# A change to a kernel

A Trainium2 kernel in Tile for eight cores. Each change is traced through the code before it is run; then its result is given, and at the end why.

## The inputs

From the reference program:

~~~python
D_MODEL = 1024
BATCH = 1
SEQ = 512
DEPTH = 1
DA_HEADS = 8
DA_HEAD_DIM = 64
DA_V_DIM = 2 * DA_HEAD_DIM
DA_QK = DA_HEADS * 2 * DA_HEAD_DIM
DA_WIDTH = DA_HEADS * DA_V_DIM
DN_HEADS = 8
DN_KEY_DIM = 128
DN_VAL_DIM = 128
DN_QK = DN_HEADS * DN_KEY_DIM
DN_WIDTH = DN_HEADS * DN_VAL_DIM
DN_CONV = 4
DN_CHUNK = 64
MEM_LEN = 256
CA_HEADS = 4
CA_HEAD_DIM = 256
CA_WIDTH = CA_HEADS * CA_HEAD_DIM
N_BRANCH = 3
BRANCH_WIDTH = 1024
D_FF = 4 * D_MODEL
REL_BUCKETS = 32
REL_MAX_EXACT = 16
REL_MAX_DIST = 128
Q_BLOCK = 128
EPS = 1e-6
IN_SPLITS = (DA_QK, DA_QK, DA_WIDTH,
             DN_QK, DN_QK, DN_WIDTH, DN_WIDTH,
             DN_HEADS, DN_HEADS,
             CA_WIDTH,
             N_BRANCH * D_MODEL)
IN_WIDTH = sum(IN_SPLITS)
SPLIT_IDX = tuple(int(i) for i in np.cumsum(IN_SPLITS)[:-1])
kernel_name = "hybrid_diffattn_gdn_memxattn_gated_merge"
_drawn_inputs = setup_float32
def setup_float32(seed: int = 0) -> dict:
    key = jax.random.key(0)
    ks = jax.random.split(key, 24)
    nrm = jax.random.normal
    f32 = jnp.float32
    return {
        "x": nrm(ks[0], (BATCH, SEQ, D_MODEL), f32),
        "mem": nrm(ks[1], (BATCH, MEM_LEN, D_MODEL), f32),
        "rel_bias": 0.5 * nrm(ks[2], (REL_BUCKETS, DA_HEADS), f32),
        "w_in": nrm(ks[3], (DEPTH, D_MODEL, IN_WIDTH), f32) * D_MODEL ** -0.5,
        "conv_w": nrm(ks[4], (DEPTH, DN_CONV, 2 * DN_QK + DN_WIDTH), f32) * DN_CONV ** -0.5,
        "dn_a_log": jnp.log(jax.random.uniform(ks[5], (DEPTH, DN_HEADS), f32, 1.0, 16.0)),
        "dn_dt_bias": 0.1 * nrm(ks[6], (DEPTH, DN_HEADS), f32),
        "dn_norm_g": 1.0 + 0.1 * nrm(ks[7], (DEPTH, DN_VAL_DIM), f32),
        "da_lambda": 0.1 * nrm(ks[8], (DEPTH, 4, DA_HEAD_DIM), f32),
        "da_subln_g": 1.0 + 0.1 * nrm(ks[9], (DEPTH, DA_V_DIM), f32),
        "mem_norm_g": 1.0 + 0.1 * nrm(ks[10], (DEPTH, D_MODEL), f32),
        "w_mem_kv": nrm(ks[11], (DEPTH, D_MODEL, 2 * CA_WIDTH), f32) * D_MODEL ** -0.5,
        "w_branch": nrm(ks[12], (DEPTH, N_BRANCH, BRANCH_WIDTH, D_MODEL), f32) * BRANCH_WIDTH ** -0.5,
        "w_out": nrm(ks[13], (DEPTH, D_MODEL, D_MODEL), f32) * D_MODEL ** -0.5,
        "ln_mix_pre": 1.0 + 0.1 * nrm(ks[14], (DEPTH, D_MODEL), f32),
        "ln_mix_post": 1.0 + 0.1 * nrm(ks[15], (DEPTH, D_MODEL), f32),
        "ln_ff_pre": 1.0 + 0.1 * nrm(ks[16], (DEPTH, D_MODEL), f32),
        "ln_ff_post": 1.0 + 0.1 * nrm(ks[17], (DEPTH, D_MODEL), f32),
        "w_ff1": nrm(ks[18], (DEPTH, D_MODEL, D_FF), f32) * D_MODEL ** -0.5,
        "w_ff2": nrm(ks[19], (DEPTH, D_FF, D_MODEL), f32) * D_FF ** -0.5,
    }
def setup_float32(seed=0):
    import zlib
    import numpy as np
    out = dict(_drawn_inputs(seed))
    spreads = {}
    factors = {'dn_dt_bias': 36.675,
     'mem_norm_g': 4.746,
     'dn_a_log': 3.177,
     'dn_norm_g': 4.55,
     'da_subln_g': 2.768}
    for name, (base, spread) in spreads.items():
        noise = np.random.default_rng([zlib.crc32(name.encode()), seed]).standard_normal(out[name].shape)
        drawn = base * np.exp(spread * noise) if base else spread * noise
        out[name] = __import__('jax').numpy.asarray(drawn.astype(out[name].dtype))
    for name, factor in factors.items():
        out[name] = (out[name] * factor).astype(out[name].dtype)
    return out
def setup_inputs():
    return {k: jnp.asarray(v).astype(jnp.bfloat16) for k, v in setup_float32(0).items()}
~~~

## The kernel

This version passes the check below. Parts that the changes do not touch are left out, as marked.

~~~python
import math
from contextlib import ExitStack
import numpy as np
import ml_dtypes
import concourse.bass as bass
from concourse import mybir
F32 = mybir.dt.float32
BF = mybir.dt.bfloat16
AF = mybir.ActivationFunctionType
OP = mybir.AluOpType
AX = mybir.AxisListType
ALL8 = ("core_a", "core_b", "hbm")
GROUP = [list(range(8))]
EPS = 1e-6
START_WARM = 40
WARM = 52
NEG = -1e30
SYNC = mybir.DependencyInfo(mybir.DependencyClass.Sync, mybir.DependencyReason.DATA)
LEVELS = (1, 2, 4, 8, 16, 32, 64)
def input_shard_spec():
    return {
        "rel_bias": (None, ALL8),
        "dn_a_log": (None, ALL8),
        "dn_dt_bias": (None, ALL8),
        "w_ff1": (None, None, ALL8),
    }
def _bucket_of(dist):
    d = np.maximum(dist, 1).astype(np.float32)
    large = 16 + (np.log(d / np.float32(16)) / np.float32(np.log(8.0)) * np.float32(16)).astype(np.int32)
    large = np.minimum(large, 31)
    return np.where(dist < 16, dist, large)
def _consts():
    bf = ml_dtypes.bfloat16
    ident = np.eye(128, dtype=np.float32)
# ... lines 35 to 55 left out
def kernel(tc, ins, outs):
    nc = tc.nc
    V, S, G, PE, SP = nc.vector, nc.scalar, nc.gpsimd, nc.tensor, nc.sync
# ... lines 59 to 65 left out
    with ExitStack() as ctx:
        wp = ctx.enter_context(tc.tile_pool(name="wp", bufs=1))
        tp = ctx.enter_context(tc.tile_pool(name="tp", bufs=2))
        PSUM = bass.MemoryType.PSUM
        ps = ctx.enter_context(tc.tile_pool(name="ps", bufs=1, space=PSUM))
        p1 = ExitStack()
        sb = p1.enter_context(tc.tile_pool(name="sb", bufs=1))
        def W(shape, name, dt=BF, tag=None):
            return wp.tile(shape, dt, name=name, tag=tag or name)
        def B(shape, name, dt=BF):
            return sb.tile(shape, dt, name=name, tag=name)
        cnt = [0]
        def T(shape, name, dt=F32, bufs=2):
            cnt[0] += 1
            return tp.tile(shape, dt, name=f"{name}_{cnt[0]}", tag=name, bufs=bufs)
        NB = {"pd": 3, "pa": 2, "pw": 1, "pc": 1, "pg": 1}
        def P(shape, dt=F32, tag="pd"):
            cnt[0] += 1
            return ps.tile(shape, dt, name=f"{tag}_{cnt[0]}", tag=tag, bufs=NB[tag])
        ident = W([128, 128], "ident")
        S.dma_start(out=ident[:], in_=ident_d[:, :])
        rows_a = W([8, 128], "rows_a")
        S.dma_start(out=rows_a[:, :], in_=ins["ln_mix_pre"][0].rearrange("(k p) -> k p", p=128))
# ... lines 89 to 92 left out
        w_in = ins["w_in"][0].rearrange("(k p) n -> p k n", p=128)
        def load_cols(name, off, tag, n=128, mult=128):
            t = W([128, 8, n], name, tag=tag)
            SP.dma_start(out=t[:], in_=w_in[:, :, bass.ds(pid * mult + off, n)])
            return t
# ... lines 98 to 108 left out
        G.dma_start(out=oh[:], in_=oh_d[:, :])
        rel33 = W([33, 1], "rel33")
        V.memset(rel33[32:33, :], 1.0)
        G.dma_start(out=rel33[0:32, :], in_=ins["rel_bias"][:, :])
        G.dma_start(out=rows[0:8, :], in_=ins["mem_norm_g"][0].rearrange("(k p) -> k p", p=128))
        G.dma_start(out=rows[8:16, :], in_=ins["ln_ff_pre"][0].rearrange("(k p) -> k p", p=128))
        G.dma_start(out=rows[16:17, :], in_=ins["da_subln_g"][:, :])
        G.dma_start(out=rows[17:18, :], in_=ins["dn_norm_g"][:, :])
        G.dma_start(out=rows[30:38, :], in_=ins["ln_mix_post"][0].rearrange("(k p) -> k p", p=128))
        G.dma_start(out=rows[38:46, :], in_=ins["ln_ff_post"][0].rearrange("(k p) -> k p", p=128))
        alog = B([128, 1], "alog")
        G.dma_start(out=alog[:], in_=ins["dn_a_log"][0].partition_broadcast(128))
        dtb = B([128, 1], "dtb")
        G.dma_start(out=dtb[:], in_=ins["dn_dt_bias"][0].partition_broadcast(128))
        upper = B([128, 128], "upper", F32)
        G.dma_start(out=upper[:], in_=upper_d[:, :])
        pack = W([128, 10 * 128], "pack")
        G.dma_start(out=pack[:], in_=pack_d[:, :])
        lamv = W([128, 256], "lamv")
        G.dma_start(out=lamv[:], in_=ins["da_lambda"][0].flatten().partition_broadcast(128))
# ... lines 129 to 144 left out
        wbr = ins["w_branch"][0].rearrange("i (k p) n -> i p k n", p=128)
        w_br = [None, None, None]
        ts = [W([128, 2, 1024], f"w_bra{k}", tag=f"b{k}") for k in range(4)]
        for k in range(4):
# ... lines 149 to 155 left out
        for k in range(8):
            t = W([128, 1024], f"w_brb{k}", tag=f"s{4 + k}")
            SP.dma_start(out=t[:], in_=wbr[1, :, k, :])
            w_br[1].append(t[:])
        w_out = W([128, 8, 1024], "w_out")
        w_ov = ins["w_out"][0].rearrange("(k p) n -> p k n", p=128)
# ... lines 162 to 167 left out
        S.preload_act_table_set("natural_log_exp_and_others")
        def warm(after, n):
            with tc.issue_after(after.ins):
                for _ in range(n):
                    PE.matmul(warm_ps[0][:, 0:128], lhsT=onesb[:], rhs=onesb[:], start=True, stop=True)
        mhalf = W([128, 8], "mhalf", F32)
        V.memset(mhalf[:], -0.5)
        epsb = W([128, 3], "epsb", F32)
        V.memset(epsb[:, 2:3], math.log(EPS))
        V.memset(epsb[:, 0:1], EPS)
        V.memset(epsb[:, 1:2], 4 * EPS)
        ones32 = B([128, 128], "ones32", F32)
        V.memset(ones32[:], 1.0)
        onesb = W([128, 128], "onesb")
        V.memset(onesb[:], 1.0)
        warm_ps = [P([128, 512], tag="pc")]
        for _ in range(START_WARM):
            PE.matmul(warm_ps[0][:, 0:128], lhsT=onesb[:], rhs=onesb[:], start=True, stop=True)
        def rsqrt(out, in_, scale, eps, n, tag="rsq_d"):
            t = T([128, 8], tag)
            V.tensor_scalar(out=t[:, 0:n], in0=in_, scalar1=float(scale), scalar2=float(eps), op0=OP.mult, op1=OP.add)
            return G.tensor_tensor(out=out, in0=t[:, 0:n], in1=mhalf[:, 0:n], op=OP.pow)
        def rsqrt_act(out, in_, scale, bias):
            S.activation(out=out, in_=in_, func=AF.Ln, scale=float(scale), bias=bias)
            return S.activation(out=out, in_=out, func=AF.Exp, scale=-0.5)
        pca_ps = P([128, 8], BF, tag="pa")
        PE.transpose(pca_ps[:, :], rows_a[:, :], ident[0:8, 0:8])
        pca = W([128, 8], "pca", F32)
        V.tensor_copy(out=pca[:], in_=pca_ps[:, :])
        ssx = W([128, 4], "ssx", F32)
        rx = W([128, 4], "rx", F32)
        xn = x_sb
        xT = [W([128, 512], f"xT{k}") for k in range(8)]
        trs = [P([128, 2, 512], BF, tag="pd" if k < 3 else "pg") for k in range(4)]
        for t in range(4):
            junk = T([128, 1024], "junk", BF)
            if t % 2 == 0:
                S.activation(out=junk[:], in_=x_sb[t][:], func=AF.Square, accum_out=ssx[:, t:t + 1])
            else:
                V.scalar_tensor_tensor(out=junk[:], in0=x_sb[t][:], scalar=1.0, in1=x_sb[t][:], op0=OP.mult,
                                       op1=OP.mult, accum_out=ssx[:, t:t + 1])
            rsqrt_act(rx[:, t:t + 1], ssx[:, t:t + 1], 1.0 / 1024, epsb[:, 0:1])
            V.tensor_scalar(out=xn[t][:], in0=x_sb[t][:], scalar1=rx[:, t:t + 1], scalar2=None, op0=OP.mult)
            for k in range(8):
                PE.transpose(trs[k // 2][:, k % 2, t * 128:(t + 1) * 128], xn[t][:, k * 128:(k + 1) * 128], ident[:])
        urow = W([1, 640], "urow")
        pr = P([128, 512], tag="pw")
        PE.matmul(pr[0:1, :], lhsT=rel33[:], rhs=oh[:, 0:512], start=True, stop=True)
        S.activation(out=urow[:, 0:512], in_=pr[0:1, :], func=AF.Copy)
        pr = P([128, 128], tag="pa")
        PE.matmul(pr[0:1, :], lhsT=rel33[:], rhs=oh[:, 512:640], start=True, stop=True)
        S.activation(out=urow[:, 512:640], in_=pr[0:1, :], func=AF.Copy)
        R = W([128, 512], "R")
        ua = urow[:]
        toep = bass.AP(tensor=ua.tensor, offset=ua.offset, ap=[[ua.ap[0][0], 1], [1, 128], [1, 512]])
        G.dma_start(out=R[:], in_=toep)
        for k in range(8):
            if k % 2 == 0:
                vx = V.tensor_scalar(out=xT[k][:], in0=trs[k // 2][:, 0, :], scalar1=pca[:, k:k + 1], scalar2=None,
                                     op0=OP.mult)
            else:
                sx = S.activation(out=xT[k][:], in_=trs[k // 2][:, 1, :], func=AF.Copy, scale=pca[:, k:k + 1])
        def proj(w, lo=0, tag="pg", inst=False):
            p = P([128, 512], tag=tag)
            for k in range(8):
                i = PE.matmul(p[:], lhsT=w[:, k, lo:lo + 128], rhs=xT[k][:], start=k == 0, stop=k == 7)
            return (p, i) if inst else p
        late_start = ExitStack()
        late_start.enter_context(tc.issue_after(vx.ins))
        late_start.enter_context(tc.issue_after(sx.ins))
        pcb_ps = P([128, 64], BF, tag="pa")
        PE.transpose(pcb_ps[:, 0:46], rows[:, :], ident[0:46, 0:46])
        pcb = W([128, 46], "pcb", F32)
        V.tensor_copy(out=pcb[:], in_=pcb_ps[:, 0:46])
        V.tensor_copy(out=wtm[:, :, 256:257], in_=wba[:, :, bass.ds(pidv, 1)])
        V.tensor_copy(out=wtm[:, :, 257:258], in_=wba[:, :, bass.ds(pidv + 8, 1)])
# ... lines 244 to 254 left out
        S.activation(out=xc[0][:, 3:515], in_=p[:], func=AF.Copy)
# ... lines 256 to 265 left out
        V.tensor_scalar(out=ba[:, 1, :], in0=ba[:, 1, :], scalar1=dtb[:, 0:1], scalar2=None, op0=OP.add)
        absba = B([128, 8], "absba", F32)
        baf = ba[:].rearrange("p a b -> p (a b)")
        V.scalar_tensor_tensor(out=absba[:], in0=baf, scalar=-1.0, in1=baf, op0=OP.mult, op1=OP.max)
        ealog = B([128, 1], "ealog", F32)
        S.activation(out=ealog[:], in_=alog[:], func=AF.Exp)
        eba = B([128, 8], "eba", F32)
        S.activation(out=eba[:], in_=absba[:], func=AF.Exp, scale=-1.0)
        lnba = B([128, 8], "lnba", F32)
        lni = S.activation(out=lnba[:], in_=eba[:], func=AF.Ln, bias=1.0)
        with tc.issue_after(lni.ins):
            S.preload_act_table_set("exp_and_others")
        lnb = B([128, 4], "lnb", F32)
        V.scalar_tensor_tensor(out=lnb[:], in0=ba[:, 0, :], scalar=0.0, in1=lnba[:, 0:4], op0=OP.min, op1=OP.subtract)
        g = B([128, 4], "g", F32)
        V.scalar_tensor_tensor(out=g[:], in0=ba[:, 1, :], scalar=0.0, in1=lnba[:, 4:8], op0=OP.max, op1=OP.add)
        V.tensor_scalar(out=g[:], in0=g[:], scalar1=ealog[:, 0:1], scalar2=-1.0, op0=OP.mult, op1=OP.mult)
        late_start.close()
        p, pqi = proj(w_q, tag="pd", inst=True)
        vz = S.activation(out=xc[1][:, 3:515], in_=p[:], func=AF.Copy)
        gp = P([128, 16])
        PE.matmul(gp[:, 0:4], lhsT=upper[:], rhs=g[:], start=True, stop=True)
        PE.matmul(gp[:, 4:8], lhsT=ones32[:], rhs=g[:], start=True, stop=True)
        gcl = B([128, 8], "gcl", F32)
        V.tensor_copy(out=gcl[:], in_=gp[:, 0:8])
        gcol, glast = gcl[:, 0:4], gcl[:, 4:8]
        sc_in = B([128, 16], "sc_in", F32)
        V.tensor_copy(out=sc_in[:, 0:8], in_=gcl[:])
        V.tensor_tensor(out=sc_in[:, 8:12], in0=glast, in1=gcol, op=OP.subtract)
        V.tensor_tensor(out=sc_in[:, 12:16], in0=gcol, in1=lnb[:], op=OP.add)
        sce = B([128, 20], "sce", F32)
        S.activation(out=sce[:, 0:16], in_=sc_in[:], func=AF.Exp)
        S.activation(out=sce[:, 16:20], in_=lnb[:], func=AF.Exp)
        e_g, e_last, e_tail, e_bg, beta = (sce[:, 4 * i:4 * i + 4] for i in range(5))
        ngcol = B([128, 4], "ngcol", F32)
        V.tensor_scalar(out=ngcol[:], in0=gcol, scalar1=-1.0, scalar2=None, op0=OP.mult)
        gbc = B([128, 4, 128], "gbc", F32)
        G.tensor_copy(out=gbc[:], in_=g[:].unsqueeze(2).to_broadcast([128, 4, 128]))
# ... lines 304 to 307 left out
        gl = B([128, 4, 128], "gl", F32)
        V.tensor_tensor(out=gl[:], in0=gr[:], in1=mask_l.unsqueeze(1).to_broadcast([128, 4, 128]), op=OP.add)
        V.tensor_tensor(out=ga[:], in0=gr[:], in1=mask_a.unsqueeze(1).to_broadcast([128, 4, 128]), op=OP.add)
        e1, e3 = ga, gl
        def bc(a):
            return a.unsqueeze(2).to_broadcast([128, 4, 128])
        hi = []
        def conv(s):
            p = P([128, 4, 128])
            for t in range(4):
                for j in range(4):
                    PE.matmul(p[:, t, :], lhsT=xc[s][:, t * 128 + j:t * 128 + j + 128], rhs=dg[s][:, j, :],
                              start=j == 0, stop=j == 3)
            th = T([128, 4, 128], "th")
            S.activation(out=th[:], in_=p[:], func=AF.Tanh, scale=0.5)
            h = B([128, 4, 128], f"h{s}")
            hi.append(V.scalar_tensor_tensor(out=h[:], in0=th[:], scalar=1.0, in1=p[:], op0=OP.add, op1=OP.mult))
            return h
        rqk = B([128, 2, 4], "rqk", F32)
        ssqk = B([128, 2, 4], "ssqk", F32)
        def l2hat(h, i):
            sqt = T([128, 4, 128], "sqt", bufs=1)
            if i == 0:
                V.tensor_tensor(out=sqt[:], in0=h[:], in1=h[:], op=OP.mult)
                V.tensor_reduce(out=ssqk[:, i, :], in_=sqt[:], axis=AX.X, op=OP.add)
            else:
                for c in range(4):
                    S.activation(out=sqt[:, c, :], in_=h[:, c, :], func=AF.Square, accum_out=ssqk[:, i, c:c + 1])
            pw = rsqrt(rqk[:, i, :], ssqk[:, i, :], 1.0 if i == 0 else 128.0, 4 * EPS if i == 0 else 512 * EPS, 4)
            return pw
        def hat(h, i):
            ht = B([128, 4, 128], f"hat{i}")
            V.tensor_tensor(out=ht[:], in0=h[:], in1=bc(rqk[:, i, :]), op=OP.mult)
            return ht
        def tr4(src, name, eng):
            p = P([128, 4, 128], BF)
            for c in range(4):
                PE.transpose(p[:, c, :], src[:, c, :], ident[:])
            o = B([128, 4, 128], name)
            if eng == 0:
                V.tensor_copy(out=o[:], in_=p[:])
            else:
                S.activation(out=o[:], in_=p[:], func=AF.Copy)
            return o
        hk = conv(0)
        for c in range(4):
            S.activation(out=e3[:, c, :], in_=gl[:, c, :], func=AF.Exp, scale=-1.0, bias=sc_in[:, 12 + c:13 + c])
        l2hat(hk, 0)
        khat = hat(hk, 0)
        p = proj(w_v, tag="pg")
        S.activation(out=xc[2][:, 3:515], in_=p[:], func=AF.Copy)
        hq = conv(1)
        pw = l2hat(hq, 1)
        ssm = W([128, 2], "ssm", F32)
        rm = W([128, 2], "rm", F32)
        mn = mem_sb
        for t in range(2):
            junk = T([128, 1024], "junk", BF)
            S.activation(out=junk[:], in_=mem_sb[t][:], func=AF.Square, accum_out=ssm[:, t:t + 1])
        rsqrt(rm[:], ssm[:], 1.0 / 1024, EPS, 2, "rsq_m")
        kT = tr4(khat, "kT", 0)
        p = P([128, 4, 128])
# ... lines 370 to 372 left out
        V.scalar_tensor_tensor(out=negL[:], in0=p[:], scalar=-1.0, in1=e3[:], op0=OP.mult, op1=OP.mult)
        xi = []
        XX = [B([128, 2, 2, 128], f"XX{h}") for h in range(2)]
        def x_init():
            idb = ident[:].unsqueeze(1).to_broadcast([128, 2, 128])
            for hh in range(2):
                p = P([128, 2, 128])
                for c in range(2):
                    PE.matmul(p[:, c, :], lhsT=nls[0][:, hh * 2 + c, :], rhs=ident[:], start=True, stop=True)
                V.tensor_tensor(out=XX[hh][:, 0], in0=p[:], in1=idb, op=OP.add)
                xi.append(V.tensor_tensor(out=XX[hh][:, 1], in0=nls[0][:, hh * 2:hh * 2 + 2, :], in1=idb, op=OP.add))
        nls = []
        for li in range(len(LEVELS)):
            t = B([128, 4, 128], f"nl{li}")
            with tc.issue_after(pw.ins):
                nli = (V if li < 3 else G).tensor_tensor(out=t[:], in0=negL[:],
                                                         in1=lvm[li].unsqueeze(1).to_broadcast([128, 4, 128]), op=OP.mult)
            if li == 1:
                x_init()
            nls.append(t)
        def part(ap, s, odd):
            return ap.rearrange("p c (b two s) -> p (c b) two s", two=2, s=s)[:, :, odd, :]
        def level(li):
            s = LEVELS[li]
            nb = 64 // s
# ... lines 398 to 422 left out
        V.tensor_scalar(out=nbg[:], in0=e_bg, scalar1=-1.0, scalar2=None, op0=OP.mult)
        hb = B([128, 4], "hb", F32)
        V.tensor_scalar(out=hb[:], in0=beta, scalar1=0.5, scalar2=None, op0=OP.mult)
# ... lines 426 to 431 left out
        G.tensor_tensor(out=qd[:], in0=qhat[:], in1=bc(e_g), op=OP.mult)
        vk = B([128, 4, 256], "vk")
        with tc.issue_after(nli.ins):
            G.tensor_tensor(out=vk[:, :, 128:256], in0=khat[:], in1=bc(nbg[:]), op=OP.mult)
            G.tensor_tensor(out=vk[:, :, 0:128], in0=hv[:], in1=bc(hb[:]), op=OP.mult)
        kt = B([128, 4, 128], "kt")
        with tc.issue_after(nli.ins):
            G.tensor_tensor(out=kt[:], in0=khat[:], in1=bc(e_tail), op=OP.mult)
        qT = tr4(qhat, "qT", 1)
# ... lines 441 to 444 left out
        V.tensor_tensor(out=aT[:], in0=p[:], in1=e1[:], op=OP.mult)
# ... lines 446 to 448 left out
        thz = T([128, 4, 128], "th")
        S.activation(out=thz[:], in_=zf[:], func=AF.Tanh, scale=0.5)
        sz = B([128, 4, 128], "sz", F32)
        G.tensor_tensor(out=thz[:], in0=thz[:], in1=zf[:], op=OP.mult)
        G.tensor_tensor(out=sz[:], in0=thz[:], in1=zf[:], op=OP.add)
        level(6)
        last_act = []
        gth = [W([128, 512], f"gth{i}") for i in range(3)]
        def gate(i, tag):
            p = proj(w_g[i], tag=tag)
            last_act.append(S.activation(out=gth[i][:], in_=p[:], func=AF.Tanh, scale=0.5))
        uw = B([128, 4, 256], "uw")
        for hh in range(2):
# ... lines 462 to 464 left out
            if hh == 0:
                V.tensor_copy(out=uw[:, 0:2, :], in_=p[:])
            else:
                S.activation(out=uw[:, 2:4, :], in_=p[:], func=AF.Copy)
        sbf = [B([128, 128], f"sbf{c}") for c in range(3)]
        sf = B([128, 128], "sf", F32)
        sp0 = P([128, 128])
        PE.matmul(sp0[:], lhsT=kt[:, 0, :], rhs=uw[:, 0, 0:128], start=True, stop=True)
        V.tensor_copy(out=sbf[0][:], in_=sp0[:])
        V.tensor_copy(out=sf[:], in_=sp0[:])
# ... lines 475 to 477 left out
        amT = B([128, 2, 128], "amT")
        S.activation(out=amT[:], in_=am[:], func=AF.Copy)
        for c in (1, 2):
            p = P([128, 128])
            PE.matmul(p[:], lhsT=kt[:, c, :], rhs=uw[:, c, 0:128], start=True, stop=False)
            PE.matmul(p[:], lhsT=amT[:, c - 1, :], rhs=sbf[c - 1][:], start=False, stop=True)
            V.scalar_tensor_tensor(out=sbf[c][:], in0=sf[:], scalar=e_last[:, c:c + 1], in1=p[:], op0=OP.mult, op1=OP.add)
            if c < 2:
                V.scalar_tensor_tensor(out=sf[:], in0=sf[:], scalar=e_last[:, c:c + 1], in1=p[:], op0=OP.mult, op1=OP.add)
        gate(0, "pg")
        qe = P([128, 3, 128])
        for c in (1, 2, 3):
            PE.matmul(qe[:, c - 1, :], lhsT=uw[:, c, 128:256], rhs=aT[:, c, :], start=True, stop=True)
        qeT = B([128, 3, 128], "qeT")
        V.tensor_tensor(out=qeT[:], in0=qe[:], in1=qdT[:, 1:4, :], op=OP.add)
        ybT = W([128, 512], "ybT")
        sso = W([128, 4], "sso", F32)
        ro = B([128, 4], "ro", F32)
        gdn = B([128, 1], "gdn", F32)
        V.tensor_scalar(out=gdn[:], in0=pcb[:, 17:18], scalar1=0.5, scalar2=None, op0=OP.mult)
        po = P([128, 4, 128])
        for c in range(4):
            PE.matmul(po[:, c, :], lhsT=aT[:, c, :], rhs=uw[:, c, 0:128], start=True, stop=c == 0)
            if c > 0:
                PE.matmul(po[:, c, :], lhsT=qeT[:, c - 1, :], rhs=sbf[c - 1][:], start=False, stop=True)
        for c in range(4):
            jk = T([128, 128], "jk", BF)
            S.activation(out=jk[:], in_=po[:, c, :], func=AF.Square, accum_out=sso[:, c:c + 1])
        oz32 = T([128, 4, 128], "sqt", bufs=1)
        V.tensor_tensor(out=oz32[:], in0=po[:], in1=sz[:], op=OP.mult)
        rsqrt(ro[:], sso[:], 1.0 / 128, EPS, 4)
        oz = sb.tile([128, 4, 128], BF, name="oz", tag="hat1")
        V.tensor_tensor(out=oz[:], in0=oz32[:], in1=bc(ro[:]), op=OP.mult)
        gate(1, "pd")
        pt = P([128, 4, 128], BF)
        for c in range(4):
            PE.transpose(pt[:, c, :], oz[:, c, :], ident[:])
        S.activation(out=ybT[:], in_=pt[:].rearrange("p a b -> p (a b)"), func=AF.Copy, scale=gdn[:, 0:1])
        p1.close()
        late = ctx.enter_context(tc.tile_pool(name="late", bufs=1, reuse_waits="tile"))
        late_tiles = [late.tile([128, 2, 1024], BF, name=f"w2e{i}", tag=f"w2e{i}") for i in range(8)]
        ordered = tc.issue_after(hi[1].ins)
        ordered.__enter__()
        lam_t = T([128, 128], "lam_t", bufs=1)
        lam_s = W([128, 2], "lam_s", F32)
        V.tensor_tensor(out=lam_t[:].rearrange("p (a b) -> p a b", a=2),
                        in0=lamv[:].rearrange("p (a c b) -> p a c b", a=2, c=2)[:, :, 0, :],
                        in1=lamv[:].rearrange("p (a c b) -> p a c b", a=2, c=2)[:, :, 1, :], op=OP.mult)
        V.tensor_reduce(out=lam_s[:], in_=lam_t[:].rearrange("p (a b) -> p a b", a=2), axis=AX.X, op=OP.add)
        lam_e = W([128, 2], "lam_e", F32)
        S.activation(out=lam_e[:], in_=lam_s[:], func=AF.Exp)
        lam_neg = W([128, 1], "lam_neg", F32)
        V.scalar_tensor_tensor(out=lam_neg[:], in0=lam_e[:, 1:2], scalar=-0.2, in1=lam_e[:, 0:1], op0=OP.add,
                               op1=OP.subtract)
        ordered.__exit__(None, None, None)
        qz = W([128, 2, 512], "qz")
        V.memset(qz[:], 0.0)
        p = proj(w_daq, tag="pa")
        S.activation(out=qz[0:64, 0, :], in_=p[0:64, :], func=AF.Copy)
        S.activation(out=qz[64:128, 1, :], in_=p[64:128, :], func=AF.Copy)
        kda = W([128, 512], "kda")
        p = proj(w_dak, tag="pa")
        S.activation(out=kda[:], in_=p[:], func=AF.Copy)
        yaT = W([128, 512], "yaT")
        gsub = W([128, 1], "gsub", F32)
        V.tensor_scalar(out=gsub[:], in0=pcb[:, 16:17], scalar1=0.8, scalar2=None, op0=OP.mult)
        ssa = W([128, 4], "ssa", F32)
        ra = W([128, 4], "ra", F32)
        for qb in (3, 2, 1, 0):
            kc = (qb + 1) * 128
            pps, sms = [], []
            for m in range(2):
                sp_ = P([128, 512], tag="pa")
                PE.matmul(sp_[:, 0:kc], lhsT=qz[:, m, qb * 128:(qb + 1) * 128], rhs=kda[:, 0:kc], start=True, stop=False)
                lo = max(kc - 256, 0)
                PE.matmul(sp_[:, lo:kc], lhsT=anti, rhs=R[:, 512 - kc + lo:512], start=False, stop=True)
                mx = T([128, 1], f"mx{m}")
                V.tensor_reduce(out=mx[:], in_=sp_[:, 0:kc], axis=AX.X, op=OP.max)
                V.tensor_scalar(out=mx[:], in0=mx[:], scalar1=-0.125, scalar2=None, op0=OP.mult)
                pp = T([128, 512], f"pp{m}", BF)
                sm = T([128, 1], f"sm{m}")
                last_act.append(S.activation(out=pp[:, 0:kc], in_=sp_[:, 0:kc], func=AF.Exp, scale=0.125, bias=mx[:],
                                             accum_out=sm[:]))
                pps.append(pp)
                sms.append(sm)
            c1 = T([128, 1], "c1")
            V.reciprocal(out=c1[:], in_=sms[1][:])
            V.scalar_tensor_tensor(out=c1[:], in0=c1[:], scalar=lam_neg[:, 0:1], in1=sms[0][:], op0=OP.mult, op1=OP.mult)
            z2 = T([128, 1], "z2")
            V.scalar_tensor_tensor(out=z2[:], in0=sms[0][:], scalar=EPS, in1=sms[0][:], op0=OP.mult, op1=OP.mult)
            ww = T([128, 512], "ww", BF)
            V.scalar_tensor_tensor(out=ww[:, 0:kc], in0=pps[1][:, 0:kc], scalar=c1[:], in1=pps[0][:, 0:kc], op0=OP.mult,
                                   op1=OP.add)
            work = P([128, 512], tag="pw")
            pt = work[:, 0:256].bitcast(BF)
            for kb in range(qb + 1):
                PE.transpose(pt[:, kb * 128:(kb + 1) * 128], ww[:, kb * 128:(kb + 1) * 128], ident[:])
            wTd = T([128, 512], "wTd", BF)
            V.tensor_copy(out=wTd[:, 0:kc], in_=pt[:, 0:kc])
            po = work[:, 256:384]
            for kb in range(qb + 1):
                PE.matmul(po, lhsT=wTd[:, kb * 128:(kb + 1) * 128], rhs=vda[:, kb, :], start=kb == 0, stop=kb == qb)
            jk = T([128, 128], "jka", BF)
            S.activation(out=jk[:], in_=po, func=AF.Square, accum_out=ssa[:, qb:qb + 1])
            V.scalar_tensor_tensor(out=z2[:], in0=ssa[:, qb:qb + 1], scalar=1.0 / 128, in1=z2[:], op0=OP.mult, op1=OP.add)
            G.tensor_tensor(out=ra[:, qb:qb + 1], in0=z2[:], in1=mhalf[:, 0:1], op=OP.pow)
            on = T([128, 128], "on", BF)
            V.tensor_scalar(out=on[:], in0=po, scalar1=ra[:, qb:qb + 1], scalar2=None, op0=OP.mult)
            pt = work[:, 384:448].bitcast(BF)
            PE.transpose(pt, on[:], ident[:])
            yai = S.activation(out=yaT[:, qb * 128:(qb + 1) * 128], in_=pt, func=AF.Copy, scale=gsub[:, 0:1])
        for t in range(2):
            V.tensor_scalar(out=mn[t][:], in0=mem_sb[t][:], scalar1=rm[:, t:t + 1], scalar2=None, op0=OP.mult)
        mT = W([128, 8, 256], "mT", tag="q3")
        for kk in range(2):
            tr = P([128, 4, 256], BF, tag="pc")
            for j in range(4):
                for t in range(2):
                    k = kk * 4 + j
                    PE.transpose(tr[:, j, t * 128:(t + 1) * 128], mn[t][:, k * 128:(k + 1) * 128], ident[:])
            for j in range(4):
                k = kk * 4 + j
                S.activation(out=mT[:, k, :], in_=tr[:, j, :], func=AF.Copy, scale=pcb[:, k:k + 1])
        mkT = W([128, 2, 256], "mkT")
        p = P([128, 2, 256], tag="pc")
        for j in range(2):
            for k in range(8):
                PE.matmul(p[:, j, :], lhsT=w_mk[:, k, j * 128:(j + 1) * 128], rhs=mT[:, k, :], start=k == 0, stop=k == 7)
        S.activation(out=mkT[:], in_=p[:], func=AF.Copy)
        mv = W([128, 2, 128], "mv")
        p = P([128, 2, 128], tag="pc")
        for j in range(2):
            for k in range(8):
                PE.matmul(p[:, j, :], lhsT=mT[:, k, j * 128:(j + 1) * 128], rhs=w_mv[:, k, :], start=k == 0, stop=k == 7)
        S.activation(out=mv[:], in_=p[:], func=AF.Copy)
        cqT = [W([128, 512], f"cqT{j}") for j in range(2)]
        for j in range(2):
            p = proj(w_cq, j * 128)
            S.activation(out=cqT[j][:], in_=p[:], func=AF.Copy)
        pn = W([128, 4, 256], "pn")
        for tt in range(2):
            p = P([128, 2, 256], tag="pc" if tt == 0 else "pd")
            for j in range(2):
                t = tt * 2 + j
                for kd in range(2):
                    PE.matmul(p[:, j, :], lhsT=cqT[kd][:, t * 128:(t + 1) * 128], rhs=mkT[:, kd, :], start=kd == 0,
                              stop=kd == 1)
            mx = T([128, 2], "mxc")
            V.tensor_reduce(out=mx[:], in_=p[:], axis=AX.X, op=OP.max)
            V.tensor_scalar(out=mx[:], in0=mx[:], scalar1=-0.0625, scalar2=None, op0=OP.mult)
            sm = T([128, 2], "smc")
            pc = T([128, 2, 256], "pc", BF, bufs=1)
            for j in range(2):
                last_act.append(S.activation(out=pc[:, j, :], in_=p[:, j, :], func=AF.Exp, scale=0.0625,
                                             bias=mx[:, j:j + 1], accum_out=sm[:, j:j + 1]))
            V.reciprocal(out=sm[:], in_=sm[:])
            for j in range(2):
                V.tensor_scalar(out=pn[:, tt * 2 + j, :], in0=pc[:, j, :], scalar1=sm[:, j:j + 1], scalar2=None, op0=OP.mult)
        gate(2, "pg")
        pt = P([128, 2, 512], BF, tag="pc")
        for mb in range(2):
            for t in range(4):
                PE.transpose(pt[:, mb, t * 128:(t + 1) * 128], pn[:, t, mb * 128:(mb + 1) * 128], ident[:])
        pcT = W([128, 2, 512], "pcT")
        V.tensor_copy(out=pcT[:, 0], in_=pt[:, 0])
        S.activation(out=pcT[:, 1], in_=pt[:, 1], func=AF.Copy)
        p = P([128, 512], tag="pc")
        for mb in range(2):
            PE.matmul(p[:], lhsT=mv[:, mb, :], rhs=pcT[:, mb, :], start=mb == 0, stop=mb == 1)
        ycT = W([128, 512], "ycT")
        yci = S.activation(out=ycT[:], in_=p[:], func=AF.Copy)
        w1 = [W([128, 512], f"w1_{k}", tag=f"xT{k}") for k in range(8)]
        w2 = [late_tiles[0:4], late_tiles[4:8], [W([128, 2, 1024], f"w2b{k}", tag=f"b{k}") for k in range(4)],
              [W([128, 2, 1024], f"w2q{k}", tag=f"q{k}") for k in range(4)]]
        w2v = ins["w_ff2"][0].rearrange("(r m p) n -> m p r n", p=128, m=4)
        w1v = ins["w_ff1"][0].rearrange("(k p) n -> k p n", p=128)
        paced = []
        def load_w2(i, after=None, js=range(4)):
            for j in js:
                d = SP.dma_start(out=w2[i][j][:], in_=w2v[i, :, 2 * j:2 * j + 2, :])
                first = paced[-2] if len(paced) > 1 else None
                for one in (first, after):
                    if one is not None:
                        tc.add_manual_dep(d.ins, one.ins.name, SYNC, reason="pace of the weight loads")
                paced.append(d)
        load_w2(0)
        load_w2(1, js=(0,))
        grv = [W([128, 8, 64], f"grv{i}") for i in range(3)]
        yrv = [W([128, 8, 64], f"yrv{i}") for i in range(3)]
        mix = W([128, 8, 64], "mix", tag="gth0")
        def exchange(pairs, stream=None):
            with tc.collective(replica_groups=GROUP, shared_outs=[dst[:] for _, dst in pairs], sems=len(pairs),
                               stream=stream) as cc:
                for i, (src, dst) in enumerate(pairs):
                    cc.remote_dma_broadcast_einops(dst[:], src[:].rearrange("p (s f) -> p s f", s=8),
                                                   remote_sem=cc.sems[i], rearrange="R p S f -> S p R f")
                for i, (src, dst) in enumerate(pairs):
                    cc.wait_inc(cc.sems[i], 16, acquire=[dst[:]])
        acc = [None]
        def branch(i):
            p = P([128, 8, 64], tag="pd")
            for oc in range(8):
                for k in range(8):
                    mi = PE.matmul(p[:, oc, :], lhsT=w_br[i][k][:, oc * 128:(oc + 1) * 128], rhs=yrv[i][:, k, :],
                                   start=k == 0, stop=k == 7)
                    if i == 2 and oc == 0 and k == 0:
                        load_w2(1, mi, (1, 2, 3))
                        for kk in range(8):
                            d = SP.dma_start(out=w1[kk][:], in_=w1v[kk])
                            tc.add_manual_dep(d.ins, mi.ins.name, SYNC, reason="weights after the exchange")
            t = W([128, 8, 64], f"mixt{i}", F32, tag=("pn", "xr", "pcT")[i])
            mxi = V.scalar_tensor_tensor(out=t[:], in0=grv[i][:], scalar=1.0, in1=p[:], op0=OP.add, op1=OP.mult)
            if acc[0] is None:
                acc[0] = t
            elif i == 2:
                V.tensor_tensor(out=acc[0][:], in0=acc[0][:], in1=t[:], op=OP.add)
            else:
                V.tensor_tensor(out=mix[:], in0=acc[0][:], in1=t[:], op=OP.add)
            return mxi
        exchange([(gth[0], grv[0]), (ybT, yrv[1]), (gth[1], grv[1]), (gth[2], grv[2])])
        branch(1)
        exchange([(yaT, yrv[0]), (ycT, yrv[2])], "y")
        branch(2)
        mxi = branch(0)
        with ExitStack() as after:
            for one in last_act + [yci, yai]:
                after.enter_context(tc.issue_after(one.ins))
            S.preload_act_table_set("natural_log_exp_and_others")
            xresT = W([128, 8, 64], "xresT")
            xg2 = W([128, 8, 64], "xg2", F32, tag="pack")
            g12 = W([128, 8], "g12", F32)
            G.tensor_tensor(out=g12[:], in0=pcb[:, 30:38], in1=pcb[:, 8:16], op=OP.mult)
            pt = P([128, 8, 64], BF, tag="pg")
            for k in range(8):
                PE.transpose(pt[:, k, :], xr[:, k * 128:(k + 1) * 128], ident[0:64, 0:64])
            S.activation(out=xresT[:], in_=pt[:], func=AF.Copy)
            G.tensor_tensor(out=xg2[:], in0=xresT[:], in1=pcb[:, 8:16].unsqueeze(2).to_broadcast([128, 8, 64]), op=OP.mult)
        load_w2(3, mxi, (0, 1))
        def bk(a):
            return a.unsqueeze(1).to_broadcast([128, 8, 64])
        def gk(lo):
            return pcb[:, lo:lo + 8].unsqueeze(2).to_broadcast([128, 8, 64])
        def tok_ssq(src):
            sq = T([128, 8, 64], "sq", BF)
            pp_ = P([128, 64], tag="pw")
            for h in range(2):
                S.activation(out=sq[:, 4 * h:4 * h + 4], in_=src[:, 4 * h:4 * h + 4], func=AF.Square)
                for k in range(4 * h, 4 * h + 4):
                    i = PE.matmul(pp_[:], lhsT=onesb[:], rhs=sq[:, k, :], start=k == 0, stop=k == 7)
            return pp_, i
        po = P([128, 8, 64], tag="pc")
        for oc in range(8):
# ... lines 730 to 735 left out
        V.tensor_tensor(out=og[:], in0=po[:], in1=g12[:].unsqueeze(2).to_broadcast([128, 8, 64]), op=OP.mult)
        n2 = [W([128, 4, 64], f"n2_{h}") for h in range(2)]
        for h in range(2):
            sl = slice(4 * h, 4 * h + 4)
            V.tensor_tensor(out=og[:, sl], in0=og[:, sl], in1=r1[:].unsqueeze(1).to_broadcast([128, 4, 64]), op=OP.mult)
            n2i = V.tensor_tensor(out=n2[h][:], in0=og[:, sl], in1=xg2[:, sl], op=OP.add)
        n2r = [W([128, 8, 256], f"n2r{h}", tag=f"c{h}") for h in range(2)]
        hid = [W([128, 512], f"hid{m}", tag=("kda", "mkT", "R", "vda")[m]) for m in range(4)]
        hidr = [W([128, 8, 64], f"hidr{m}", tag=("cqT0", "cqT1", "hr2", "hr3")[m]) for m in range(4)]
        with tc.collective(replica_groups=GROUP, shared_outs=[t[:] for t in n2r], sems=2) as cc:
            for h in range(2):
                cc.remote_dma_broadcast_einops(n2r[h][:], n2[h][:].rearrange("p k t -> p (k t)"), remote_sem=cc.sems[h],
# ... lines 748 to 751 left out
        warm(si, WARM)
        pm = [P([128, 512], tag="pd" if m < 3 else "pg") for m in range(4)]
        for h in range(2):
            for m in range(4):
# ... lines 756 to 769 left out
        V.tensor_tensor(out=hg[:], in0=hg[:], in1=bk(r1[:]), op=OP.mult)
        V.tensor_tensor(out=hres[:], in0=hg[:], in1=xresT[:], op=OP.add)
        pp_, _ = tok_ssq(hres)
        e2 = W([128, 64], "e2", F32)
        S.activation(out=e2[:], in_=pp_[:], func=AF.Ln, scale=1.0 / 1024, bias=epsb[:, 0:1])
        S.activation(out=e2[:], in_=e2[:], func=AF.Exp, scale=2.0, bias=epsb[:, 2:3])
# ... lines 776 to 789 left out
        V.scalar_tensor_tensor(out=r3[:], in0=pp_[:], scalar=1.0 / 1024, in1=e2[:], op0=OP.mult, op1=OP.add)
        S.activation(out=r3[:], in_=r3[:], func=AF.Ln)
        S.activation(out=r3[:], in_=r3[:], func=AF.Exp, scale=-0.5)
        fg = T([128, 8, 64], "th")
        V.tensor_tensor(out=fg[:], in0=pf[:], in1=gk(38), op=OP.mult)
# ... lines 795 to 815 left out
        S.dma_start(out=ov[1], in_=finr[1][:])
~~~

## The check

Each version is built for the chip and then run in the instruction-level simulator with its race detector on. The run must end, and the outputs must be finite and agree with the reference within bounds. A version can fail by a data race, a semaphore race, a deadlock, NaN or inf, wrong values, a read of memory that it has not written, or a refusal by the build. The simulator fills memory that was never written with NaN and refuses most reads of bytes that still belong to an earlier tile. Tile gives a tile its slot at its first write; tiles of one tag take their slots in the order in which the code first writes them, while other ready work may be reordered; a deadlock over slots is found when the kernel is built. The race detector takes semaphore waits and drains, with what follows from them, as order. Queue order serves between TensorE's matmuls and transposes, except in the row-tile case below; on another engine it does not order a compute instruction's write after an earlier compute instruction's read, whatever the distance. It also counts as data races, when nothing orders them, two engines on one PSUM bank and 32-partition quadrant, reads included; two matmuls from different row tiles of one tiling mode into one bank and quadrant; and two Pool instructions in which different Q7 cores both read or both write the same 16 partitions, the cores being counted from each operand's start partition. A wait on an engine's compute instruction covers its earlier compute instructions. Most reads of SBUF or PSUM bytes last written under another tensor's name are refused, padding included.

## Change 1, to the kernel above

~~~diff
--- before.py
+++ after.py
@@ -187,6 +187,11 @@
             t = T([128, 8], tag)
             V.tensor_scalar(out=t[:, 0:n], in0=in_, scalar1=float(scale), scalar2=float(eps), op0=OP.mult, op1=OP.add)
             return G.tensor_tensor(out=out, in0=t[:, 0:n], in1=mhalf[:, 0:n], op=OP.pow)
+        def rsqrt_sum(out, in_, eps):
+            n = in_.shape[-1]
+            t = T([128, 8], "rsq_s")
+            V.tensor_scalar(out=t[:, 0:n], in0=in_, scalar1=eps, scalar2=None, op0=OP.add)
+            return G.tensor_tensor(out=out, in0=t[:, 0:n], in1=mhalf[:, 0:n], op=OP.pow)
         def rsqrt_act(out, in_, scale, bias):
             S.activation(out=out, in_=in_, func=AF.Ln, scale=float(scale), bias=bias)
             return S.activation(out=out, in_=out, func=AF.Exp, scale=-0.5)
@@ -333,7 +338,10 @@
             else:
                 for c in range(4):
                     S.activation(out=sqt[:, c, :], in_=h[:, c, :], func=AF.Square, accum_out=ssqk[:, i, c:c + 1])
-            pw = rsqrt(rqk[:, i, :], ssqk[:, i, :], 1.0 if i == 0 else 128.0, 4 * EPS if i == 0 else 512 * EPS, 4)
+            if i == 0:
+                pw = rsqrt_sum(rqk[:, i, :], ssqk[:, i, :], 4 * EPS)
+            else:
+                pw = rsqrt(rqk[:, i, :], ssqk[:, i, :], 128.0, 512 * EPS, 4)
             return pw
         def hat(h, i):
             ht = B([128, 4, 128], f"hat{i}")
@@ -484,7 +492,6 @@
             V.scalar_tensor_tensor(out=sbf[c][:], in0=sf[:], scalar=e_last[:, c:c + 1], in1=p[:], op0=OP.mult, op1=OP.add)
             if c < 2:
                 V.scalar_tensor_tensor(out=sf[:], in0=sf[:], scalar=e_last[:, c:c + 1], in1=p[:], op0=OP.mult, op1=OP.add)
-        gate(0, "pg")
         qe = P([128, 3, 128])
         for c in (1, 2, 3):
             PE.matmul(qe[:, c - 1, :], lhsT=uw[:, c, 128:256], rhs=aT[:, c, :], start=True, stop=True)
@@ -494,7 +501,7 @@
         sso = W([128, 4], "sso", F32)
         ro = B([128, 4], "ro", F32)
         gdn = B([128, 1], "gdn", F32)
-        V.tensor_scalar(out=gdn[:], in0=pcb[:, 17:18], scalar1=0.5, scalar2=None, op0=OP.mult)
+        V.tensor_scalar(out=gdn[:], in0=pcb[:, 17:18], scalar1=0.5 * math.sqrt(128), scalar2=None, op0=OP.mult)
         po = P([128, 4, 128])
         for c in range(4):
             PE.matmul(po[:, c, :], lhsT=aT[:, c, :], rhs=uw[:, c, 0:128], start=True, stop=c == 0)
@@ -505,10 +512,10 @@
             S.activation(out=jk[:], in_=po[:, c, :], func=AF.Square, accum_out=sso[:, c:c + 1])
         oz32 = T([128, 4, 128], "sqt", bufs=1)
         V.tensor_tensor(out=oz32[:], in0=po[:], in1=sz[:], op=OP.mult)
-        rsqrt(ro[:], sso[:], 1.0 / 128, EPS, 4)
+        rsqrt_sum(ro[:], sso[:], 128 * EPS)
         oz = sb.tile([128, 4, 128], BF, name="oz", tag="hat1")
         V.tensor_tensor(out=oz[:], in0=oz32[:], in1=bc(ro[:]), op=OP.mult)
-        gate(1, "pd")
+        gate(0, "pd")
         pt = P([128, 4, 128], BF)
         for c in range(4):
             PE.transpose(pt[:, c, :], oz[:, c, :], ident[:])
@@ -540,10 +547,11 @@
         S.activation(out=kda[:], in_=p[:], func=AF.Copy)
         yaT = W([128, 512], "yaT")
         gsub = W([128, 1], "gsub", F32)
-        V.tensor_scalar(out=gsub[:], in0=pcb[:, 16:17], scalar1=0.8, scalar2=None, op0=OP.mult)
+        V.tensor_scalar(out=gsub[:], in0=pcb[:, 16:17], scalar1=0.8 * math.sqrt(128), scalar2=None, op0=OP.mult)
         ssa = W([128, 4], "ssa", F32)
         ra = W([128, 4], "ra", F32)
-        for qb in (3, 2, 1, 0):
+        yai = []
+        def da_block(qb):
             kc = (qb + 1) * 128
             pps, sms = [], []
             for m in range(2):
@@ -564,7 +572,7 @@
             V.reciprocal(out=c1[:], in_=sms[1][:])
             V.scalar_tensor_tensor(out=c1[:], in0=c1[:], scalar=lam_neg[:, 0:1], in1=sms[0][:], op0=OP.mult, op1=OP.mult)
             z2 = T([128, 1], "z2")
-            V.scalar_tensor_tensor(out=z2[:], in0=sms[0][:], scalar=EPS, in1=sms[0][:], op0=OP.mult, op1=OP.mult)
+            V.scalar_tensor_tensor(out=z2[:], in0=sms[0][:], scalar=128 * EPS, in1=sms[0][:], op0=OP.mult, op1=OP.mult)
             ww = T([128, 512], "ww", BF)
             V.scalar_tensor_tensor(out=ww[:, 0:kc], in0=pps[1][:, 0:kc], scalar=c1[:], in1=pps[0][:, 0:kc], op0=OP.mult,
                                    op1=OP.add)
@@ -579,13 +587,12 @@
                 PE.matmul(po, lhsT=wTd[:, kb * 128:(kb + 1) * 128], rhs=vda[:, kb, :], start=kb == 0, stop=kb == qb)
             jk = T([128, 128], "jka", BF)
             S.activation(out=jk[:], in_=po, func=AF.Square, accum_out=ssa[:, qb:qb + 1])
-            V.scalar_tensor_tensor(out=z2[:], in0=ssa[:, qb:qb + 1], scalar=1.0 / 128, in1=z2[:], op0=OP.mult, op1=OP.add)
-            G.tensor_tensor(out=ra[:, qb:qb + 1], in0=z2[:], in1=mhalf[:, 0:1], op=OP.pow)
+            rsqrt_sum(ra[:, qb:qb + 1], ssa[:, qb:qb + 1], z2[:, 0:1])
             on = T([128, 128], "on", BF)
             V.tensor_scalar(out=on[:], in0=po, scalar1=ra[:, qb:qb + 1], scalar2=None, op0=OP.mult)
             pt = work[:, 384:448].bitcast(BF)
             PE.transpose(pt, on[:], ident[:])
-            yai = S.activation(out=yaT[:, qb * 128:(qb + 1) * 128], in_=pt, func=AF.Copy, scale=gsub[:, 0:1])
+            yai.append(S.activation(out=yaT[:, qb * 128:(qb + 1) * 128], in_=pt, func=AF.Copy, scale=gsub[:, 0:1]))
         for t in range(2):
             V.tensor_scalar(out=mn[t][:], in0=mem_sb[t][:], scalar1=rm[:, t:t + 1], scalar2=None, op0=OP.mult)
         mT = W([128, 8, 256], "mT", tag="q3")
@@ -598,6 +605,7 @@
             for j in range(4):
                 k = kk * 4 + j
                 S.activation(out=mT[:, k, :], in_=tr[:, j, :], func=AF.Copy, scale=pcb[:, k:k + 1])
+        da_block(3)
         mkT = W([128, 2, 256], "mkT")
         p = P([128, 2, 256], tag="pc")
         for j in range(2):
@@ -610,12 +618,13 @@
             for k in range(8):
                 PE.matmul(p[:, j, :], lhsT=mT[:, k, j * 128:(j + 1) * 128], rhs=w_mv[:, k, :], start=k == 0, stop=k == 7)
         S.activation(out=mv[:], in_=p[:], func=AF.Copy)
+        da_block(2)
         cqT = [W([128, 512], f"cqT{j}") for j in range(2)]
         for j in range(2):
             p = proj(w_cq, j * 128)
             S.activation(out=cqT[j][:], in_=p[:], func=AF.Copy)
         pn = W([128, 4, 256], "pn")
-        for tt in range(2):
+        def ca_scores(tt):
             p = P([128, 2, 256], tag="pc" if tt == 0 else "pd")
             for j in range(2):
                 t = tt * 2 + j
@@ -633,7 +642,10 @@
             V.reciprocal(out=sm[:], in_=sm[:])
             for j in range(2):
                 V.tensor_scalar(out=pn[:, tt * 2 + j, :], in0=pc[:, j, :], scalar1=sm[:, j:j + 1], scalar2=None, op0=OP.mult)
-        gate(2, "pg")
+        ca_scores(0)
+        da_block(1)
+        ca_scores(1)
+        da_block(0)
         pt = P([128, 2, 512], BF, tag="pc")
         for mb in range(2):
             for t in range(4):
@@ -646,6 +658,7 @@
             PE.matmul(p[:], lhsT=mv[:, mb, :], rhs=pcT[:, mb, :], start=mb == 0, stop=mb == 1)
         ycT = W([128, 512], "ycT")
         yci = S.activation(out=ycT[:], in_=p[:], func=AF.Copy)
+        gate(1, "pg")
         w1 = [W([128, 512], f"w1_{k}", tag=f"xT{k}") for k in range(8)]
         w2 = [late_tiles[0:4], late_tiles[4:8], [W([128, 2, 1024], f"w2b{k}", tag=f"b{k}") for k in range(4)],
               [W([128, 2, 1024], f"w2q{k}", tag=f"q{k}") for k in range(4)]]
@@ -674,6 +687,7 @@
                 for i, (src, dst) in enumerate(pairs):
                     cc.wait_inc(cc.sems[i], 16, acquire=[dst[:]])
         acc = [None]
+        bp = [None] * 3
         def branch(i):
             p = P([128, 8, 64], tag="pd")
             for oc in range(8):
@@ -685,6 +699,9 @@
                         for kk in range(8):
                             d = SP.dma_start(out=w1[kk][:], in_=w1v[kk])
                             tc.add_manual_dep(d.ins, mi.ins.name, SYNC, reason="weights after the exchange")
+            bp[i] = p
+        def mixin(i):
+            p = bp[i]
             t = W([128, 8, 64], f"mixt{i}", F32, tag=("pn", "xr", "pcT")[i])
             mxi = V.scalar_tensor_tensor(out=t[:], in0=grv[i][:], scalar=1.0, in1=p[:], op0=OP.add, op1=OP.mult)
             if acc[0] is None:
@@ -694,13 +711,18 @@
             else:
                 V.tensor_tensor(out=mix[:], in0=acc[0][:], in1=t[:], op=OP.add)
             return mxi
-        exchange([(gth[0], grv[0]), (ybT, yrv[1]), (gth[1], grv[1]), (gth[2], grv[2])])
-        branch(1)
-        exchange([(yaT, yrv[0]), (ycT, yrv[2])], "y")
+        exchange([(ybT, yrv[1]), (gth[0], grv[0])])
+        with tc.issue_after(yai[-1].ins):
+            branch(1)
+        gate(2, "pg")
+        exchange([(gth[1], grv[1]), (yaT, yrv[0]), (ycT, yrv[2]), (gth[2], grv[2])], "y")
+        mixin(1)
         branch(2)
-        mxi = branch(0)
+        mixin(2)
+        branch(0)
+        mxi = mixin(0)
         with ExitStack() as after:
-            for one in last_act + [yci, yai]:
+            for one in last_act + [yci] + yai:
                 after.enter_context(tc.issue_after(one.ins))
             S.preload_act_table_set("natural_log_exp_and_others")
             xresT = W([128, 8, 64], "xresT")
~~~

### Trace

1. Hunks in order.
 - New `rsqrt_sum`: tag "rsq_s", [128,8] fp32, two slots; a V add, then a G pow.
 - `l2hat`: i = 0 goes to `rsqrt_sum`, i = 1 keeps `rsqrt`.
 - `gate(0, "pg")` removed before `qe`; `gdn` gains sqrt(128); `ro` goes through `rsqrt_sum`; `gate(1, "pd")` becomes `gate(0, "pd")`.
 - `gsub` gains sqrt(128); the qb loop becomes `da_block`; `z2` uses 128*EPS; `ra` goes through `rsqrt_sum` with `z2[:, 0:1]`; `yai` becomes a list.
 - `da_block(3)`, (2), (1), (0) are called between the memory-attention parts, whose score loop becomes `ca_scores`; `gate(2, "pg")` leaves that place.
 - `gate(1, "pg")` after `ycT`.
 - `branch` split into `branch` and `mixin` through `bp`.
 - Exchanges regrouped: two pairs on the default stream, four on "y"; `gate(2, "pg")` lies between them; `branch(1)` sits in an `issue_after`.
 - The `after` stack takes the list `yai`.

2. Algebra of the norms. Before, `ro` = (s/128 + EPS)^-0.5, which equals sqrt(128)·(s + 128·EPS)^-0.5. `rsqrt_sum(ro[:], sso[:], 128 * EPS)` drops sqrt(128), and `gdn` now holds 0.5·sqrt(128). The product through `oz`, the transpose and `scale=gdn[:, 0:1]` is unchanged. For `ra`: (ssa/128 + EPS·s0²)^-0.5 = sqrt(128)·(ssa + 128·EPS·s0²)^-0.5; `z2` = s0·128·EPS·s0, and `gsub` = 0.8·sqrt(128)·g. For `l2hat` i = 0 the old scale was 1.0, so nothing is missing. bf16 `oz` and `on` shrink by about 11, which costs no relative precision.

3. Operands of `rsqrt_sum`. n is 4 for `ssqk[:, 0, :]` and `sso[:]`, and 1 for `ssa[:, qb:qb+1]`. `scalar1=eps` is a float twice and a [128,1] fp32 SBUF operand in `da_block`; the Trainium skill's VectorE page allows a per-partition scalar at its own dtype. All operands start at partition 0, so no quadrants differ. The G pow reads SBUF only. `t[:, 0:n]` is written by V just before G reads it, and `mhalf` is filled by the early memset. Could the missing in-place write of `z2` leave it unwritten? No: the `scalar_tensor_tensor` with 128*EPS writes it before `ww`. The space growth is 2 × 32 bytes.

4. Names inside the new functions. `da_block` assigns kc, pps, sms, sp_, c1, z2, ww, work, pt, wTd, po, jk and on locally. It reads `qz`, `kda`, `anti`, `R`, `lam_neg`, `vda`, `ssa`, `ra`, `gsub` and `yaT`, all made before the first call. `ca_scores` assigns p, mx, sm and pc locally, and `pn` exists before its first call. `mixin` returns `mxi`, and `mxi = mixin(0)` feeds `load_w2(3, mxi, (0, 1))`. `bp[i] = p` precedes each `mixin(i)`: order b1, m1, b2, m2, b0, m0.

5. PSUM tags by first write.
 - "pc" (one slot): tr, tr, mkT's p, mv's p, ca_scores(0), pt, ycT's p, then po. Each is evacuated by an ACT or V read written before the next; `da_block` never touches "pc".
 - "pa" (two): the sp_ pairs; "pw" (one): `work` for qb = 3, 2, 1, 0, each ended by its `yai` activation.
 - "pg" (one): cq0, cq1, gate(1), gate(2), then the `xr` transposes' pt. cq and the gates read only `xT` and their weights.
 - "pd" (three): gate(0), pt, ca_scores(1), b1, b2, b0, then `pm`. b1 is now held until `mixin(1)`, which comes before `branch(2)` in code. Even with all three held, b2 and b0 wait on earlier tiles only, and `pm[0]` waits for `mixin(1)`.

 No tag waits on a later tile of its own.

6. Slots of SBUF tags with late readers. `mixt1` has tag "xr", and `xr[:, k * 128:...]` is read by transposes written later in the code; is there a cycle if `xr` holds that slot? `mixin(1)` would wait for those transposes, they wait for "pg" after gate(2), and gate(2) waits for gate(1). gate(2)'s matmuls need `xT`, `w_g[2]` and that slot; its ACT writes `gth[2]`. None of these waits on `mixin(1)`, and PE may take the transposes early. The chain ends there.

7. `w1` has tag `xT{k}`, and its tile() calls precede gate(2), which still reads `xT`. Does gate(2) read released bytes? A slot goes out at first write, which is `SP.dma_start(out=w1[kk][:]...)` inside `branch(2)`, later in code than gate(2). So the DMA waits for gate(2)'s matmuls, and they wait on nothing of `branch(2)`. `mix` has tag "gth0" and is written in `mixin(0)`, after exchange 1 reads `gth[0]`. `mixt0` on "pn" and `mixt2` on "pcT" come after their last readers.

8. `w_g` loads and their tags are left out. If w_g[2] shares a slot with a `w_brb` tile, branch(1) would wait for gate(2), traced after it. The same holds for `mT` on "q3": gate(1) needs cq0 and cq1, which read no `mT`.

9. The `issue_after(yai[-1].ins)` around `branch(1)`: the edge is added to instructions on that instruction's engine. `yai[-1]` is ACT, and branch(1) traces only PE matmuls since the SP loads need i == 2. It adds nothing and cannot close a cycle.

10. Exchanges. Exchange 1 sends `ybT` and `gth[0]`, both written earlier; `len(pairs)` gives 2 sems and the waits loop over the same two. Exchange "y" has 4 sems for gth1, yaT, ycT and gth2. Readers: branch(1) reads `yrv[1]` and mixin(1) reads `grv[1]`, and mixin(1) is written after exchange "y", which delivers `grv[1]`. branch(2) reads `yrv[2]`, mixin(2) `grv[2]`, branch(0) `yrv[0]`, mixin(0) `grv[0]` from exchange 1. All are received before being read.
 Across cores: branch(1) may hold PE until exchange 1 arrives, and gate(2) behind it feeds exchange "y". Exchange 1's senders need nothing after branch(1), so each core can send before it waits. Default-stream semaphores are next used by the n2 exchange, on which every core depends through `mix`; default-stream handling is left to `tc.collective`, and the per-pair count of 16 is unaltered.

11. ACT tables. Gates still run Tanh beside Exp. The preload of "natural_log_exp_and_others" is placed after every entry of `last_act + [yci] + yai`. All three gates are appended before that stack is built, so gate(2) is covered. The stack's ACT edges point to earlier code only.

12. Removed work: the old `z2` update and direct pow carried waits on `ssa`, now carried by `rsqrt_sum`'s V read of `ssa[:, qb:qb+1]`. `work` still goes PE, V, PE, ACT, V, PE, ACT within one tile, so its same-bank pairs stay ordered.

13. Weighing: no certain fault was found. The riskiest new access is gate(2)'s late read of `xT` and `w_g[2]` beside the `w1` loads; it closes on `w1`'s first write standing in `branch(2)`. Some doubt remains over the left-out tags and the four-semaphore "y" stream. The forecast is a pass.

Verdict before the run: it passes the check (chance of passing: 82 in 100).

### Result

The version passed the check.

## Why change 1 passed

A near version read memory that it had not written, or went out of bounds:

~~~text
concourse.bass_interp.WorkerFailure: Worker process crashed during simulation: 1 (exit code 1), 2 (exit code 1), 3 (exit code 1), 4 (exit code 1), 5 (exit code 1), 6 (exit code 1), 7 (exit code 1), 8 (exit code 1)
Worker 1 raised RuntimeError: Attempt to read data for sbuf tensor grv1_1273 (id: 269) accessed memory that's uninitialized
(The other workers' errors are in this exception's `raised`, and on stderr.)
~~~

From that version to this one:

~~~diff
--- before.py
+++ after.py
@@ -688,4 +688,5 @@
                     cc.wait_inc(cc.sems[i], 16, acquire=[dst[:]])
         acc = [None]
+        bp = [None] * 3
         def branch(i):
             p = P([128, 8, 64], tag="pd")
@@ -699,4 +700,7 @@
                             d = SP.dma_start(out=w1[kk][:], in_=w1v[kk])
                             tc.add_manual_dep(d.ins, mi.ins.name, SYNC, reason="weights after the exchange")
+            bp[i] = p
+        def mixin(i):
+            p = bp[i]
             t = W([128, 8, 64], f"mixt{i}", F32, tag=("pn", "xr", "pcT")[i])
             mxi = V.scalar_tensor_tensor(out=t[:], in0=grv[i][:], scalar=1.0, in1=p[:], op0=OP.add, op1=OP.mult)
@@ -713,6 +717,9 @@
         gate(2, "pg")
         exchange([(gth[1], grv[1]), (yaT, yrv[0]), (ycT, yrv[2]), (gth[2], grv[2])], "y")
+        mixin(1)
         branch(2)
-        mxi = branch(0)
+        mixin(2)
+        branch(0)
+        mxi = mixin(0)
         with ExitStack() as after:
             for one in last_act + [yci] + yai:
~~~

The change moves `(gth[1], grv[1])` out of the first exchange into the "y" exchange, which is traced after `branch(1)`. The place that could break most easily is the read `in0=grv[i][:]` for i = 1.

In the near version that read still stood inside `branch(i)`, so `branch(1)` traced it before the exchange that fills `grv[1]`. The read then had no earlier write and no acquired count to wait for. The message names exactly that tensor: `sbuf tensor grv1_1273`, "uninitialized".

Here, of the received buffers, `branch(i)` reads only `yrv[i]`, and it stores `bp[i] = p`. The read is in `mixin(i)`, and `mixin(1)` stands after `exchange([(gth[1], grv[1]), ...], "y")`. Since `cc.wait_inc(cc.sems[i], 16, acquire=[dst[:]])` holds later accesses of the named buffer, the read now waits for the senders' 16. `yrv[1]` stays in the first exchange, before `branch(1)`.

The message bears out the deciding rule: by default `cc.wait_inc` executes nothing and holds no access traced before it, so a buffer filled by a collective must be read after it in traced order. In the kernel before the change, one exchange carried `grv[1]` ahead of `branch(1)`. The "pd" tile of `branch(1)`, now held longer, has its last reader in `mixin(1)`, before `branch(2)` asks for a slot.

On a chip. No chip run of this version is shown, and a pass in the simulator leaves that open.

The trace in hindsight. The forecast was right. Step 10 decided it: "mixin(1) is written after exchange "y", which delivers `grv[1]`". Step 4 gives the matching order b1, m1, b2, m2, b0, m0.

Step 13 named another access as the riskiest, `gate(2)`'s read of `xT` beside the `w1` loads, and so ranked the `grv[1]` read too low.

Step 8 rested on left-out tags of `w_g`, and step 10 left the default stream's semaphores to `tc.collective`. The pass settles, for the simulator, the doubts about those tags and about the four-pair "y" stream.

To carry over. When a received buffer is moved to a later exchange, find every read of it, including elementwise reads inside a helper that mainly does matmuls, and check that each is traced after the exchange whose `wait_inc` acquires that buffer.
